# A change to a kernel

A Trainium2 kernel in raw Bass. Each change is traced through the code before it is run; then its result is given, and at the end why.

## The inputs

From the reference program:

~~~python
D_MODEL = 1024
BATCH = 1
SEQ = 1024
DEPTH = 2
GRID_W = 64
CTX_LEN = 256
N_MIXERS = 3
N_MOD = 6
EPS = 1e-6
F32 = jnp.float32
GLA_HEADS = 4
GLA_DK = D_MODEL // 2
GLA_DV = D_MODEL
GLA_HK = GLA_DK // GLA_HEADS
GLA_HV = GLA_DV // GLA_HEADS
GLA_GATE_RANK = 16
GLA_TAU = 16.0
GLA_CHUNK = 64
GLA_IN = 2 * GLA_DK + 2 * GLA_DV
MLA_HEADS = 8
MLA_NOPE = 128
MLA_ROPE = 64
MLA_QK = MLA_NOPE + MLA_ROPE
MLA_V = 128
MLA_Q_RANK = 256
MLA_KV_RANK = 128
MLA_IN = MLA_Q_RANK + MLA_KV_RANK + MLA_ROPE
MLA_QBLOCK = 128
ROPE_THETA = 10000.0
SSM_INNER = 2 * D_MODEL
SSM_HEADDIM = 64
SSM_HEADS = SSM_INNER // SSM_HEADDIM
SSM_STATE = 128
SSM_GROUPS = 4
SSM_CONV = 3
SSM_CHUNK = 64
SSM_BC = SSM_GROUPS * SSM_STATE
SSM_XBC = SSM_INNER + 2 * SSM_BC
SSM_IN = SSM_INNER + SSM_XBC + 2 * SSM_HEADS
FFN_HIDDEN = 2816
FFN_CONV = 3
N_GLA = len(range(0, DEPTH, N_MIXERS))
N_MLA = len(range(1, DEPTH, N_MIXERS))
N_SSM = len(range(2, DEPTH, N_MIXERS))
~~~

The reference program's inputs, by name, type and shape:

~~~text
x: float32 [1, 1024, 1024]
c: float32 [1, 1024]
ctx: float32 [1, 256, 1024]
c_ctx: float32 [1024]
ada_w: float32 [2, 1024, 6144]
ada_b: float32 [2, 6144]
norm_mix_w: float32 [2, 1024]
norm_ffn_w: float32 [2, 1024]
ffn_w_up: float32 [2, 1024, 5632]
ffn_conv_w: float32 [2, 3, 5632]
ffn_conv_b: float32 [2, 5632]
ffn_w_down: float32 [2, 2816, 1024]
gla_w_in: float32 [1, 1024, 3072]
gla_w_g1: float32 [1, 2, 1024, 16]
gla_w_g2: float32 [1, 2, 16, 512]
gla_b_g: float32 [1, 2, 512]
gla_norm_w: float32 [1, 256]
gla_w_out: float32 [1, 1024, 1024]
mla_w_in: float32 [1, 1024, 448]
mla_q_a_norm: float32 [1, 256]
mla_w_uq: float32 [1, 256, 1536]
mla_kv_a_norm: float32 [1, 128]
mla_w_ukv: float32 [1, 128, 2048]
mla_q_norm: float32 [1, 192]
mla_k_norm: float32 [1, 192]
mla_w_out: float32 [1, 1024, 1024]
ssm_w_in: float32 [0, 1024, 5184]
ssm_conv_w: float32 [0, 3, 3072]
ssm_conv_b: float32 [0, 3072]
ssm_dt_bias: float32 [0, 2, 32]
ssm_a_log: float32 [0, 2, 32]
ssm_d: float32 [0, 32]
ssm_norm_w: float32 [0, 2048]
ssm_w_out: float32 [0, 2048, 1024]
~~~

## The kernel

This version passes the check below. Parts that the changes do not touch are left out, as marked.

~~~python
import itertools
from contextlib import ExitStack, contextmanager
import numpy as np
import concourse.bass as bass
from concourse import mybir
F32 = mybir.dt.float32
F32R = mybir.dt.float32r
ACT = mybir.ActivationFunctionType
ALU = mybir.AluOpType
AX = mybir.AxisListType
P = 128
D = 1024
KD = D // P
CTX, SEQ = 256, 1024
T = CTX + SEQ
NT = T // P
EPS = 1e-6
BANK = 512
# ... lines 19 to 21 left out
TAU = 16.0
# ... lines 23 to 35 left out
ALL = ((0, 256), (256, 512), (768, 512))
LATENT = ((CTX, 512), (CTX + 512, 512))
BOTH_SEQ = ((0, CTX, 1), (CTX, T, 0))
LATENT_SEQ = ((CTX, T, 0),)
def lead(groups):
    return BANK - groups[0][1]
def split_passes(w_hi, w_lo, x_hi, x_lo):
    return ((w_hi, x_hi), (w_hi, x_lo), (w_lo, x_hi))
class Chip:
    def __init__(self, nc, ctx):
        self.nc, self.ctx, self.n = nc, ctx, 0
        self.stage_sems = []
        self.ps = ctx.enter_context(nc.psum_tensor("ps", [P, 8, BANK], F32))
        self.psf = self.ps[:, :, :].rearrange("p b n -> p (b n)")
        self.total = self.at("squares_total", 218, [P, T])
    def at(self, name, kb, shape, dt=F32):
        self.n += 1
        return self.nc.alloc_sbuf_tensor_at(f"{name}_{self.n}", shape, dt, offset=int(kb * KB))
# ... lines 54 to 64 left out
    def sems(self, *names):
        return [self.sem(n) for n in names]
class Modulation:
    FIRST, REST0 = 16, 32
    def __init__(self, c, adaw_d):
        self.c, self.adaw_d = c, adaw_d
        c.mod = c.at("mod", 17, [P, 96, 2])
# ... lines 72 to 77 left out
        self.bias = c.at("adab", 99, [P, 96])
    def dot(self, dve, w, n, j, junk):
        return dve.tensor_tensor_reduce(junk, w, self.cond[:, j, :], 1.0, self.bias[:, n:n + 1],
                                        ALU.mult, ALU.add, self.c.mod[:, n, j:j + 1])
    def first(self, block, x, x_d, cond_d, adab_d, normw_d, ones_d):
# ... lines 83 to 85 left out
        bias_in, cond_in, consts_in, cond_set, mod_set, eps_set = c.sems(
# ... lines 87 to 90 left out
        def _(sp):
            sp.dma_start(self.cond[:, :, :], cond_d.broadcast_to([P, 2, D])).then_inc(cond_in, 16)
            sp.dma_start(self.bias[:, :], adab_d).then_inc(bias_in, 16)
# ... lines 94 to 100 left out
                    for dst, src in ((c.ones[:, :], ones_d[0]), (c.normw[:, :, :], normw_d),
                                     (c.ident[:, :], ones_d[1])):
                        act.dma_start(dst, src).then_inc(consts_in, 16)
            act.wait_ge(cond_in, 16)
            act.activation(self.cond[:, :, :], self.cond[:, :, :], ACT.Silu).then_inc(cond_set, 1)
        @block.vector
        def _(dve):
            dve.memset(c.eps[:, :], EPS).then_inc(eps_set, 1)
            dve.memset(c.q_scale[:, 0:GH], GDK ** -0.5).then_inc(eps_set, 1)
            dve.memset(c.q_scale[:, GH:2 * GH], 1.0).then_inc(eps_set, 1)
            dve.wait_ge(bias_in, 16)
            dve.wait_ge(cond_set, 1)
            for n in range(self.FIRST):
                dve.wait_ge(w_in[n], 16)
                for j in range(2):
                    if n:
                        dve.wait_ge(mod_set, 2 * n + j - 1)
                    self.dot(dve, raw[:, n, :], n, j, junk[:, j, :]).then_inc(mod_set, 1)
            dve.wait_ge(mod_set, 2 * self.FIRST)
            dve.wait_ge(consts_in, 48)
        return x_in, consts_in, eps_set
    def later(self, block, blocks, conds, slots, kb, junk, tiles, opened=None):
        c = self.c
        raw = c.at("adaw_ring", kb, [P, slots, D])
        w_in = [c.sem(f"adaw_ring{s}") for s in range(slots)]
        mod_set = c.sem("mod_set")
        ends = list(itertools.accumulate(len(conds(n)) for n in blocks))
        def load(sp, tile):
            if tile == 0 and opened is not None:
                sp.wait_ge(*opened)
            for i in range(tile * len(blocks) // tiles, (tile + 1) * len(blocks) // tiles):
                if i >= slots:
                    sp.wait_ge(mod_set, ends[i - slots])
                sp.dma_start(raw[:, i % slots, :], self.adaw_d[blocks[i]]).then_inc(w_in[i % slots], 16)
        @block.vector
        def _(dve):
            done = 0
            for i, n in enumerate(blocks):
                dve.wait_ge(w_in[i % slots], 16 * (i // slots + 1))
                for j in conds(n):
                    if done:
                        dve.wait_ge(mod_set, done)
                    self.dot(dve, raw[:, i % slots, :], n, j, junk).then_inc(mod_set, 1)
                    done += 1
        return load, (mod_set, ends[-1])
def normalise(c, block, layer, which, x, h_hi, h_lo, kb, first, seqs, total=None, x_in=None, consts_in=None,
              eps_set=None):
# ... lines 148 to 166 stand in the diff
        for k in range(KD if summing else 0):
            if k >= 2:
                act.wait_ge(added, k - 1)
            if x_in is not None:
                act.wait_ge(x_in[k], 16)
            act.activation(wide[:, k % 2, span], x[:, k, span], ACT.Square).then_inc(squared, 1)
        if x_in is None:
            act.wait_ge(summed, 1)
        else:
            act.wait_ge(added, KD)
            act.wait_ge(eps_set, 3)
# ... lines 178 to 195 stand in the diff
        dve.scalar_tensor_tensor(gain[:, :, 0:nj], c.mod[:, base + 8:base + 16, 0:nj], 1.0,
                                 c.normw[:, 2 * layer + which, :].unsqueeze(2).broadcast_to([P, KD, nj]),
                                 ALU.add, ALU.mult).then_inc(gain_set, 1)
        for k in range(KD if summing and x_in is None else 0):
            dve.wait_ge(squared, k + 1)
            if k == 0:
# ... lines 202 to 222 stand in the diff
            pe.wait_ge(consts_in, 48)
            for k in range(KD):
# ... lines 225 to 231 stand in the diff
            pe.wait_ge(added, KD)
        for t, m in groups:
            mm = pe.matmul(c.psf[:, pad + t - first:pad + t - first + m], c.ones[:, :], total[:, t:t + m],
                           start=True, stop=True)
        mm.then_inc(summed, 1)
    return lo_set
def weight_tiles(c, kb, kt):
    return (c.at("w_raw", kb, [P, 2, kt, P]), c.at("w_hi", kb + kt, [P, 2, kt, P], F32R),
            c.at("w_lo", kb + 2 * kt, [P, 2, kt, P], F32R))
def place_weights(c, block, w_d, kb, kt, freed):
    raw, w_hi, w_lo = weight_tiles(c, kb, kt)
    w_in, hi_set, split = c.sems("placed_in", "placed_hi_set", "placed_split")
    @block.sync
    def _(sp):
        sp.wait_ge(*freed)
        sp.dma_start(raw[:, :, :, :], w_d[0:2].rearrange("s p k n -> p s k n")).then_inc(w_in, 16)
    @block.gpsimd
    def _(pool):
        pool.wait_ge(w_in, 16)
        for s in range(2):
            pool.tensor_scalar(w_hi[:, s, :, :], raw[:, s, :, :], 1.0, 1.0, ALU.mult, ALU.mult
                               ).then_inc(hi_set, 1)
            pool.wait_ge(hi_set, s + 1)
            pool.tensor_tensor(w_lo[:, s, :, :], raw[:, s, :, :], w_hi[:, s, :, :].bitcast(F32),
                               ALU.subtract).then_inc(split, 1)
    return raw, w_hi, w_lo
def project(c, block, w_d, tiles, kt, x_hi, x_lo, groups, kb, evacuate, on="scalar", beside=None,
            squares=None, ready=None, tokens=None, load_more=None, placed=None):
    raw, w_hi, w_lo = placed or weight_tiles(c, kb, kt)
    have = 0 if placed is None else 1
    hi_set, split, done, read, squared, summed = c.sems(
        "w_hi_set", "w_split", "tile_done", "tile_read", "squared", "squares_added")
    copied = [c.sem(f"copied{s}") for s in range(2)]
    span = slice(groups[0][0], T)
    w_in = [c.sem(f"w_in{s}") for s in range(2)]
    n, pad = sum(m for _, m in groups), lead(groups)
    @block.sync
    def _(sp):
        if load_more is not None:
            for m in range(tiles):
                sp.wait_ge(split, m + 1)
                sp.dma_start(raw[:, m % 2, :, :], w_d[m]).then_inc(w_in[m % 2], 16)
                if m:
                    load_more(sp, m - 1)
            load_more(sp, tiles - 1)
            return
# ... lines 278 to 285 left out
    def _(pool):
        pool.sem_inc(split, 2 + 2 * have)
        with pool.Fori(have, tiles // 2, 1) as i:
            for s in range(2):
# ... lines 290 to 292 left out
                pool.tensor_scalar(w_hi[:, s, :, :], raw[:, s, :, :], 1.0, 1.0, ALU.mult,
                                   ALU.mult).then_inc(hi_set, 1)
                pool.wait_ge(hi_set, i * 2 + (s + 1 - 2 * have))
                pool.tensor_tensor(w_lo[:, s, :, :], raw[:, s, :, :],
                                   w_hi[:, s, :, :].bitcast(F32), ALU.subtract).then_inc(split, 1)
    @block.tensor
    def _(pe):
# ... lines 300 to 305 left out
        if ready is not None:
            pe.wait_ge(split, 4)
            for k in range(kt):
                pe.wait_ge(ready, k + 1)
                for s in range(2):
                    for t, m in groups:
                        mm = product(s, k, 3 * s * BANK + pad + t - groups[0][0], t, m)
                    if k == kt - 1:
                        mm.then_inc(done, 1)
        if tokens is not None:
            turn, finished, value = tokens
            def share(g, work):
                t, m = groups[g]
                for s, k in work:
                    mm = product(s, k, 3 * s * BANK + pad + t, t, m)
# ... lines 321 to 326 left out
            for g, (t, m) in enumerate(groups):
# ... lines 328 to 336 left out
        with pe.Fori(0 if ready is None and tokens is None else 1, tiles // 2, 1) as i:
            for s in range(2):
                pe.wait_ge(split, i * 2 + s + 3)
                pe.wait_ge(read, i * 2 + s + 1)
                for t, m in groups:
                    for k in range(kt):
                        mm = product(s, k, 3 * s * BANK + pad + t - groups[0][0], t, m)
                mm.then_inc(done, 1)
    if beside is not None and on == "vector":
        @block.scalar
        def _(act):
# ... lines 348 to 352 left out
            if squares is not None:
                x, sq, _ = squares
                with act.Fori(0, tiles // 2, 1) as i:
                    for s in range(2):
                        m = i * 2 + s
                        act.wait_ge(read, m + 3)
                        act.wait_ge(summed, m + 1)
                        act.activation(sq[:, s, span].unsqueeze(1), x[:, bass.ds(m, 1), span],
                                       ACT.Square).then_inc(squared, 1)
    @engine_of(block, on)
    def _(eng):
        eng.sem_inc(read, 2)
        def tile(i, s):
# ... lines 366 to 368 left out
            evacuate(eng, i * 2 + s, c.psf[:, 3 * s * BANK + pad:3 * s * BANK + pad + n]).then_inc(read, 1)
# ... lines 370 to 373 left out
        else:
            _, sq, total = squares
            def add(m, slot):
                eng.wait_ge(squared, m + 1)
                eng.wait_ge(summed, m + 2)
                eng.tensor_tensor(total[:, span], total[:, span], sq[:, slot, span], ALU.add
                                  ).then_inc(summed, 1)
            eng.sem_inc(summed, 1)
            eng.memset(total[:, span], 0.0).then_inc(summed, 1)
            tile(0, 0)
            with eng.Fori(0, tiles // 2 - 1, 1) as i:
                tile(i, 1)
                add(i * 2, 0)
                tile(i + 1, 0)
                add(i * 2 + 1, 1)
            tile(tiles // 2 - 1, 1)
            add(tiles - 2, 0)
            add(tiles - 1, 1)
# ... lines 392 to 394 left out
def gla_low_rank(c, block, wg1_d, h_hi, h_lo, g1, kb, psum_read):
    nc, pad = c.nc, lead(ALL)
    raw = c.at("wg1", kb, [P, KD, 64])
    w_hi = c.at("wg1_hi", kb + 2, [P, KD, 64], F32R)
    w_lo = c.at("wg1_lo", kb + 4, [P, KD, 64], F32R)
    w_in, hi_set, split, done, ones_set, read = c.sems("wg1_in", "wg1_hi_set", "wg1_split", "g1_done",
# ... lines 401 to 405 left out
    def _(pool):
        pool.memset(g1[:, :], 1.0).then_inc(ones_set, 1)
        pool.wait_ge(w_in, 16)
        pool.tensor_scalar(w_hi[:, :, :], raw[:, :, :], 1.0, 1.0, ALU.mult, ALU.mult).then_inc(hi_set, 1)
        pool.wait_ge(hi_set, 1)
        pool.tensor_tensor(w_lo[:, :, :], raw[:, :, :], w_hi[:, :, :].bitcast(F32),
                           ALU.subtract).then_inc(split, 1)
    @block.tensor
    def _(pe):
        pe.wait_ge(split, 1)
        pe.wait_ge(*psum_read)
        for t, m in ALL:
            for k in range(KD):
                for a, b in split_passes(w_hi, w_lo, h_hi, h_lo):
                    mm = pe.matmul(c.psf[0:64, pad + t:pad + t + m], a[:, k, :], b[:, k, t:t + m],
                                   start=(k == 0 and a is w_hi and b is h_hi),
# ... lines 422 to 424 left out
    def _(act):
        act.wait_ge(done, 1)
        act.wait_ge(ones_set, 1)
        for q in (0, 32):
            act.activation(g1[q:q + RANK, :], c.psf[q:q + RANK, pad:pad + T], ACT.Copy).then_inc(read, 1)
def first_value_weights(c, block, wvr_d, w_read, ring_read):
# ... lines 431 to 434 left out
    w_in, hi_set, split = c.sems("wvr0_in", "wvr0_hi_set", "wvr0_split")
# ... lines 436 to 440 left out
    def _(pool):
        pool.wait_ge(w_in, 16)
        pool.wait_ge(*ring_read)
        pool.tensor_scalar(w_hi[:, 0, :, :], raw[:, 0, :, :], 1.0, 1.0, ALU.mult, ALU.mult).then_inc(hi_set, 1)
        pool.wait_ge(hi_set, 1)
        pool.tensor_tensor(w_lo[:, 0, :, :], raw[:, 0, :, :], w_hi[:, 0, :, :].bitcast(F32),
                           ALU.subtract).then_inc(split, 1)
# ... lines 448 to 459 left out
def gla_values(c, wvr_d, vr_d, h_hi, h_lo, modulate, weights, gates, g1, w2_d, tree_d):
# ... lines 461 to 464 left out
    hi_set, split, done, read, small, tree_set = c.sems("wvr_hi_set", "wvr_split", "vr_done", "vr_read", "w2_in",
# ... lines 466 to 468 left out
    g1_copied, gate_done, gate_read, neg_set, exp_set, log_set, lg_set, lgh_set, lg_split = c.sems(
        "g1_copied", "gate_done", "gate_read", "neg_set", "exp_set", "log_set", "lg_set", "lgh_set", "lg_split")
    tree_in = c.sem("tree_in")
    GATE = 7 * BANK
# ... lines 473 to 475 left out
    with c.stage() as block:
        load_more, modulated = modulate.later(block, range(48, 96), lambda n: (0, 1) if n < 64 else (0,), 3, 77,
                                              c.psf[:, 6 * BANK:8 * BANK], tiles)
# ... lines 479 to 491 left out
        def _(pool):
            pool.sem_inc(split, 3)
            for m in range(1, tiles):
# ... lines 495 to 498 left out
                pool.tensor_scalar(w_hi[:, s, :, :], raw[:, s, :, :], 1.0, 1.0, ALU.mult,
                                   ALU.mult).then_inc(hi_set, 1)
                pool.wait_ge(hi_set, m)
                pool.tensor_tensor(w_lo[:, s, :, :], raw[:, s, :, :],
                                   w_hi[:, s, :, :].bitcast(F32), ALU.subtract).then_inc(split, 1)
# ... lines 504 to 507 left out
        def _(pe):
            def tokens(i, s, t):
                u = s * NT + t
                pe.wait_ge(read, i * (2 * NT) + u + 1)
                for k in range(KD):
                    for a, b in split_passes(h_hi, h_lo, w_hi, w_lo):
                        mm = pe.matmul(c.ps[:, u % RING, 0:W], a[:, k, t * P:(t + 1) * P],
                                       b[:, s, k, :], start=(k == 0 and a is h_hi and b is w_hi),
                                       stop=(k == KD - 1 and a is h_lo))
# ... lines 517 to 523 left out
            for s in range(2):
                pe.wait_ge(split, last * 2 + s + 3)
                for t in range(NT):
                    tokens(last, s, t)
                    if s == 1 and t in (2, 4):
# ... lines 529 to 535 left out
                        pe.matmul(c.psf[:, GATE:GATE + BANK], gates.g1s[32 * d:32 * d + RANK + 1, :],
# ... lines 537 to 539 left out
        def _(act):
# ... lines 541 to 551 left out
            def gate_copy(d):
# ... lines 553 to 555 left out
                act.activation(gates.x[:, :], c.psf[:, GATE:GATE + BANK], ACT.Copy).then_inc(gate_read, 1)
            def gate_log(d):
                act.wait_ge(neg_set, d + 1)
                act.activation(gates.lg[:, :], gates.lg[:, :], ACT.Exp).then_inc(exp_set, 1)
                act.wait_ge(exp_set, d + 1)
                act.activation(gates.lg[:, :], gates.lg[:, :], ACT.Ln, bias=1.0).then_inc(log_set, 1)
            def gate_high(d):
                act.wait_ge(lg_set, d + 1)
                act.activation(gates.lg_hi[:, d, :], gates.lg[:, :], ACT.Copy).then_inc(lgh_set, 1)
            with act.Fori(0, tiles // 4, 1) as i:
                for u in range(2 * NT):
                    tokens(i, u, ACT.Copy)
# ... lines 568 to 570 left out
            for u in range(2 * NT):
                tokens(last, u, ACT.Silu)
                if u == NT:
                    for d in range(2):
                        act.activation(gates.g1s[32 * d:32 * d + 32, :],
                                       g1[32 * d:32 * d + 32, d * P:(d + 1) * P], ACT.Copy
# ... lines 577 to 585 left out
        def _(dve):
            for d in range(2):
# ... lines 588 to 593 left out
                dve.scalar_tensor_tensor(gates.lg[:, :], gates.x[:, :], 0.0, gates.lg[:, :], ALU.min,
                                         ALU.subtract).then_inc(lg_set, 1)
                dve.wait_ge(lgh_set, d + 1)
                dve.tensor_tensor(gates.lg_lo[:, d, :], gates.lg[:, :], gates.lg_hi[:, d, :].bitcast(F32),
                                  ALU.subtract).then_inc(lg_split, 1)
def gla_scan(c, qk, v, o, g1, gates, mask_d, w2_d, vr_d):
# ... lines 600 to 611 left out
    (w2_in, mask_in, v_first, v_rest, g1_copied, gate_done, abs_set, exp_set, log_set, lg_set, lgh_set, lg_split,
     e_done, e_set, q_set, fade_set, k_set, tree_done, turned, kt_set, cleared, picked, o_done, o_added,
     ks_done, s_set) = c.sems(
# ... lines 615 to 617 left out
    E_PS, TREE_PS, DIAG_PS, O_PS, KS_PS, GATE_PS = 0, 2 * BANK, 4 * BANK, 5 * BANK, 6 * BANK, 7 * BANK
    TURN_PS = DIAG_PS + P
    gate_ps = c.psf[:, GATE_PS:GATE_PS + BANK]
# ... lines 621 to 640 left out
    with c.stage() as block:
# ... lines 642 to 662 left out
        def _(pe):
# ... lines 664 to 673 left out
            def decay(s, u):
# ... lines 675 to 677 left out
                for t in range(0, NBLK * P, BANK):
                    for n, a in enumerate((lg_hi, lg_lo)):
                        mm = pe.matmul(c.psf[:, E_PS + t:E_PS + t + BANK], a[:, d, h * P:(h + 1) * P],
                                       tree[:, d, t:t + BANK], start=(n == 0), stop=(n == 1))
                mm.then_inc(e_done, 1)
            def products(s, u, chunk):
# ... lines 684 to 688 left out
                at = TREE_PS + u % 2 * BANK
# ... lines 690 to 758 left out
        def _(act):
            act.preload_act_table_set("natural_log_exp_and_others")
            def fading(s, u):
# ... lines 762 to 764 left out
                act.activation(fade[:, u % 4:u % 4 + 1], e[:, u % 2, last:last + 1], ACT.Copy
                               ).then_inc(fade_set, 1)
            def keep_output(s, u, chunk):
                d, h = divmod(u, GH)
                act.wait_ge(o_done, s * U + (u + 3))
                act.activation(o[:, bass.ds(chunk[d], 1), h * GDV:(h + 1) * GDV],
                               c.psf[:, O_PS:O_PS + GDV].unsqueeze(1), ACT.Copy).then_inc(o_added, 1)
# ... lines 772 to 781 left out
            def gate_log(s, d):
                act.wait_ge(abs_set, s * 2 + (d + 1))
                act.activation(decayed_log[:, :], decayed_log[:, :], ACT.Exp, scale=-1.0).then_inc(exp_set, 1)
                act.wait_ge(exp_set, s * 2 + (d + 1))
                act.activation(decayed_log[:, :], decayed_log[:, :], ACT.Ln, bias=1.0).then_inc(log_set, 1)
            def gate_high(s, d):
# ... lines 788 to 790 left out
                act.activation(lg_hi[:, d, :], gate_ps, ACT.Copy).then_inc(lgh_set, 1)
            def decay(s, u):
# ... lines 793 to 797 left out
                act.activation(e[:, u % 2, :], c.psf[:, E_PS:E_PS + NBLK * P], ACT.Exp,
                               scale=1.0 / TAU).then_inc(e_set, 1)
# ... lines 800 to 833 left out
        def _(dve):
# ... lines 835 to 844 left out
            def gate_low(s, d):
                dve.wait_ge(lgh_set, s * 2 + (d + 1))
                dve.tensor_tensor(lg_lo[:, d, :], gate_ps, lg_hi[:, d, :].bitcast(F32),
                                  ALU.subtract).then_inc(lg_split, 1)
# ... lines 849 to 908 left out
def gla_finish(c, block, o, y_hi, y_lo, gnorm_d, vr_d):
# ... lines 910 to 916 left out
    small, squared, logged, rs_set, normed, gated, turned, hi_set, lo_set = c.sems(
# ... lines 918 to 933 left out
    def _(act):
        act.preload_act_table_set("natural_log_exp_and_others")
        act.sem_inc(squared, GH)
        def sums(i, s):
# ... lines 938 to 940 left out
            for h in range(GH):
                act.wait_ge(squared, t * GH + (h + 1))
                act.activation(junk[:, h, :].unsqueeze(1), o[:, bass.ds(t, 1), h * GDV:(h + 1) * GDV],
                               ACT.Square, accum_out=ms[:, s, h:h + 1]).then_inc(squared, 1)
            act.wait_ge(squared, t * GH + 2 * GH)
            act.wait_ge(normed, t * GH + GH)
            act.activation(rs[:, s, :], ms[:, s, :], ACT.Ln, scale=1.0 / GDV, bias=c.eps[:, :]
                           ).then_inc(logged, 1)
            act.wait_ge(logged, t + 1)
            act.activation(rs[:, s, :], rs[:, s, :], ACT.Exp, scale=-0.5).then_inc(rs_set, 1)
        def high(i, s):
            t = i * 2 + s
            for half in range(2):
                act.wait_ge(turned, t * 2 + (half + 5))
                act.activation(y_hi[:, 4 * half:4 * half + 4, bass.ds(t * P, P)],
                               c.ps[:, 6 + half, :].rearrange("p (k t) -> p k t", t=P),
                               ACT.Copy).then_inc(hi_set, 1)
        tiles(act, sums, high)
    @block.vector
    def _(dve):
        dve.sem_inc(gated, 2)
        dve.sem_inc(lo_set, 2)
# ... lines 963 to 976 left out
        def low(i, s):
            t = i * 2 + s
            for half in range(2):
                at = slice(4 * half, 4 * half + 4)
                dve.wait_ge(hi_set, t * 2 + (half + 1))
                dve.tensor_tensor(y_lo[:, at, bass.ds(t * P, P)],
                                  c.ps[:, 6 + half, :].rearrange("p (k t) -> p k t", t=P),
                                  y_hi[:, at, bass.ds(t * P, P)].bitcast(F32), ALU.subtract
                                  ).then_inc(lo_set, 1)
        tiles(dve, norm, low)
    def turn(pe, t):
# ... lines 988 to 990 left out
        for half in range(2):
            pe.wait_ge(lo_set, t * 2 + (half + 1))
# ... lines 993 to 997 left out
def ffn(c, block, layer, h_hi, h_lo, resid, groups, seqs, wup_d, conv_d, wdn_d, out_d, ready):
    nc = c.nc
    first = groups[0][0]
    n = T - first
    span = slice(first, T)
# ... lines 1003 to 1014 left out
    (small, dn_in, up_hi_set, up_split, dn_hi_set, dn_split, up_done, u_read, dn_done, added, centred, tap,
     silu_set, mult_set, hi_set, lo_set, tap0) = c.sems(
# ... lines 1017 to 1036 left out
    def _(sp):
# ... lines 1038 to 1044 left out
        if out_d is not None:
            for m in range(KD):
                sp.wait_ge(added, (FT - 1) * ND + G * (m + 1) + 2)
                sp.dma_start(out_d[:, m, :], resid[:, m, CTX:T]).then_inc(stored, 16)
            sp.wait_ge(stored, 16 * KD)
    @block.gpsimd
    def _(pool):
        pool.sem_inc(up_split, 2)
        pool.sem_inc(dn_split, 1)
        with pool.Fori(0, FT // 2, 1) as i:
            for s in range(2):
# ... lines 1056 to 1072 left out
                pool.tensor_tensor(dn_lo[:, s, :], dn_raw[:, :], dn_hi[:, s, :].bitcast(F32),
                                   ALU.subtract).then_inc(dn_split, 1)
    @block.tensor
    def _(pe):
        pe.sem_inc(up_done, 2)
        pe.sem_inc(dn_done, 2 * ND)
        def down(f, s, j):
            m, (t, w) = j // G, groups[j % G]
            pe.wait_ge(added, f * ND + (j + 1))
# ... lines 1082 to 1101 left out
        def body(pe, f, s, with_down):
# ... lines 1103 to 1105 left out
            for half in range(2):
# ... lines 1107 to 1109 left out
                for t, w in groups:
                    for k in range(KD):
# ... lines 1112 to 1114 left out
                        while j < ND and place[j] == step:
                            if j == 0:
                                pe.wait_ge(lo_set, f + 1)
# ... lines 1118 to 1123 left out
        pe.wait_ge(lo_set, FT + 1)
# ... lines 1125 to 1128 left out
    def _(act):
        act.wait_ge(small, 16)
        def centre(f, half):
            act.wait_ge(up_done, f * 2 + (half + 3))
            act.activation(y[:, half, span], u(half), ACT.Identity,
                           scale=cw[:, bass.ds(f * 8 + (half * 4 + 1), 1)],
                           bias=cw[:, bass.ds(f * 8 + (half * 4 + 3), 1)]).then_inc(centred, 1)
        with act.Fori(0, FT // 2, 1) as i:
            for s in range(2):
                f = i * 2 + s
                act.wait_ge(lo_set, f + 1)
                centre(f, 0)
                act.wait_ge(u_read, f * 2 + 3)
                act.activation(y[:, 0, span], y[:, 0, span], ACT.Silu).then_inc(silu_set, 1)
# ... lines 1143 to 1145 left out
                act.activation(act_hi[:, s, span], y[:, 0, span], ACT.Copy).then_inc(hi_set, 1)
    @block.vector
    def _(dve):
        dve.sem_inc(u_read, 2)
        dve.sem_inc(added, 2)
        dve.sem_inc(lo_set, 1)
        dve.wait_ge(small, 16)
        C = 2 * len(seqs)
        def convolve(f, half):
# ... lines 1155 to 1161 left out
            for q, (a, b, _) in enumerate(seqs):
                dve.wait_ge(tap, f * (2 * len(seqs)) + (half * len(seqs) + q + 1))
# ... lines 1164 to 1170 left out
        def add(f, j):
            m, (t, w) = j // G, groups[j % G]
            if j == 0:
                dve.wait_ge(added, f * ND + 2)
# ... lines 1175 to 1178 left out
            ).then_inc(added, 1)
        def body(dve, f, s, with_down):
# ... lines 1181 to 1183 left out
            dve.wait_ge(lo_set, f + 1)
# ... lines 1185 to 1193 left out
            dve.tensor_tensor(y[:, 0, span], y[:, 0, span], y[:, 1, span], ALU.mult).then_inc(mult_set, 1)
            dve.wait_ge(hi_set, f + 1)
            dve.tensor_tensor(act_lo[:, s, span], y[:, 0, span], act_hi[:, s, span].bitcast(F32),
                              ALU.subtract).then_inc(lo_set, 1)
# ... lines 1198 to 1200 left out
HALF = SEQ // 2
HK = KD // 2
SEVEN_BANKS = (4, 0, 5, 3, 1, 4, 2)
SLOTS = 3
def seven_ffn(c, block, layer, resid, wup_d, conv_d, wdn_d, out_d, holes):
    span = slice(CTX, T)
    base = layer * 48 + 24
# ... lines 1208 to 1213 left out
    rstd, w21 = c.at("rstd", 201, [P, SEQ]), c.at("w21", 205, [P, HK, HALF])
# ... lines 1215 to 1222 left out
    gain = c.at("gain", 20.75, [P, KD, 1])
# ... lines 1224 to 1226 left out
    (small, gain_set, summed, logged, rstd_set, scaled, differed, x_hi_set, x_split) = c.sems(
        "small", "gain_set", "summed", "logged", "rstd_set", "scaled", "differed", "x_hi_set", "x_split")
    (sums, w_hi_set, w_split, dn_in, dn_hi_set, dn_split, product_done, p1_set, mixed, centred, tap, u_read,
     silu_set, mult_set, hi_set, lo_set, dn_done, added, stored, edge) = c.sems(
# ... lines 1231 to 1246 left out
    def _(sp):
# ... lines 1248 to 1250 left out
        sp.wait_ge(rstd_set, 1)
# ... lines 1252 to 1259 left out
        if out_d is not None:
            for m in range(KD):
                sp.wait_ge(added, (FT - 1) * ND + 2 * (m + 1) + 2)
                sp.dma_start(out_d[:, m, :], resid[:, m, span]).then_inc(stored, 16)
            sp.wait_ge(stored, 16 * KD)
    @block.gpsimd
    def _(pool):
        a11, a12 = raw[:, 0, 0:HK, :], raw[:, 0, HK:KD, :]
        a21, a22 = raw[:, 1, 0:HK, :], raw[:, 1, HK:KD, :]
        def split(f, s, n, source):
# ... lines 1270 to 1274 left out
            pool.tensor_tensor(w_lo, source, w_hi.bitcast(F32), ALU.subtract).then_inc(w_split, 1)
        def body(pool, f, s, with_down):
# ... lines 1277 to 1281 left out
            pool.tensor_tensor(s1[:, :, :], a21, a22, ALU.add).then_inc(sums, 1)
            pool.wait_ge(sums, f * 4 + 1)
            pool.tensor_tensor(s2[:, :, :], s1[:, :, :], a11, ALU.subtract).then_inc(sums, 1)
            pool.wait_ge(sums, f * 4 + 2)
            if not with_down:
                pool.wait_ge(summed, 1)
# ... lines 1288 to 1298 left out
            pool.tensor_tensor(a21, a11, a21, ALU.subtract).then_inc(sums, 1)
            pool.wait_ge(w_split, f * 7 + 3)
            pool.tensor_tensor(s2[:, :, :], a12, s2[:, :, :], ALU.subtract).then_inc(sums, 1)
# ... lines 1302 to 1313 left out
    def _(pe):
# ... lines 1315 to 1317 left out
        mm.then_inc(summed, 1)
        pe.sem_inc(product_done, SLOTS)
        pe.sem_inc(dn_done, 1)
        def down(f, j):
            m, t = j // 2, j % 2 * HALF
            pe.wait_ge(added, f * ND + (j + 1))
# ... lines 1324 to 1327 left out
        def body(pe, f, s, with_down):
            j = 0
            for n in range(7):
# ... lines 1331 to 1340 left out
                for k in range(HK):
# ... lines 1342 to 1348 left out
                    while with_down and j < ND and place[j] == n * HK + k:
                        if j == 0:
                            pe.wait_ge(lo_set, f)
# ... lines 1352 to 1355 left out
        pe.wait_ge(lo_set, FT)
# ... lines 1357 to 1360 left out
    def _(act):
        act.preload_act_table_set("natural_log_exp_and_others")
        act.wait_ge(summed, 1)
        act.activation(rstd[:, :], u(0), ACT.Ln, scale=1.0 / D, bias=c.eps[:, :]).then_inc(logged, 1)
        act.wait_ge(logged, 1)
        act.activation(late, rstd[:, :], ACT.Exp, scale=-0.5).then_inc(rstd_set, 1)
        act.wait_ge(gain_set, 2)
        for k in range(KD):
            act.wait_ge(scaled, k + 1)
            act.activation(x_hi[:, k // HK, k % HK, :], (w11 if k < HK else w21)[:, k % HK, :], ACT.Identity,
                           bias=c.mod[:, base + k, 0:1]).then_inc(x_hi_set, 1)
# ... lines 1372 to 1376 left out
        act.activation(ua[:, :], bank(0), ACT.Copy).then_inc(p1_set, 1)
        for k in range(HK):
            act.activation(x_hi[:, 3, k, :], w11[:, k, :], ACT.Copy).then_inc(x_hi_set, 1)
# ... lines 1380 to 1387 left out
        for k in range(HK):
            act.wait_ge(x_split, 4 * HK + k + 1)
            act.activation(x_hi[:, 6, k, :], w21[:, k, :], ACT.Copy).then_inc(x_hi_set, 1)
        act.wait_ge(small, 16)
        def centre(f, half):
            act.activation(y[:, half, :], u(half), ACT.Identity,
                           scale=cw[:, bass.ds(f * 8 + (half * 4 + 1), 1)],
                           bias=cw[:, bass.ds(f * 8 + (half * 4 + 3), 1)]).then_inc(centred, 1)
# ... lines 1396 to 1398 left out
        def rounded(f, after_downs):
# ... lines 1400 to 1402 left out
            act.activation(act_hi[:, :], late, ACT.Copy).then_inc(hi_set, 1)
        def body(act, f, s, with_down):
            if with_down:
                value(f - 1)
                act.wait_ge(product_done, f * 7 + (1 + SLOTS))
                act.activation(ua[:, :], bank(0), ACT.Copy).then_inc(p1_set, 1)
# ... lines 1409 to 1417 left out
    def _(dve):
        dve.scalar_tensor_tensor(gain[:, :, :], c.mod[:, base + KD:base + 2 * KD, 0:1], 1.0,
                                 c.normw[:, 2 * layer + 1, :].unsqueeze(2), ALU.add, ALU.mult).then_inc(gain_set, 1)
        dve.tensor_tensor(shift[:, :, :], c.mod[:, base + HK:base + KD, 0:1], c.mod[:, base:base + HK, 0:1],
                          ALU.subtract).then_inc(gain_set, 1)
        dve.sem_inc(added, 2)
        def scale(k, half):
            into = ((w11, w12) if k < HK else (w21, w22))[half]
            dve.scalar_tensor_tensor(into[:, k % HK, :], resid[:, k, CTX + half * HALF:CTX + (half + 1) * HALF],
                                     gain[:, k, 0:1], late[:, half * HALF:(half + 1) * HALF], ALU.mult, ALU.mult
                                     ).then_inc(scaled, 1)
        def low(n, k, source, bias):
            dve.wait_ge(x_hi_set, n * HK + k + 1)
            dve.scalar_tensor_tensor(x_lo[:, n, k, :], source[:, k, :], bias, x_hi[:, n, k, :].bitcast(F32),
                                     ALU.add, ALU.subtract).then_inc(x_split, 1)
# ... lines 1433 to 1436 left out
        def first_sum(f):
            dve.wait_ge(p1_set, f + 1)
            dve.wait_ge(product_done, f * 7 + (2 + SLOTS))
            dve.tensor_tensor(bank(1), bank(1), ua[:, :], ALU.add).then_inc(mixed, 1)
        def second_sum(f):
            dve.wait_ge(product_done, f * 7 + (3 + SLOTS))
            dve.wait_ge(mixed, f * 7 + 1)
            dve.tensor_tensor(ua[:, :], bank(2), ua[:, :], ALU.add).then_inc(mixed, 1)
        def third_sum(f):
            dve.wait_ge(product_done, f * 7 + (4 + SLOTS))
            dve.wait_ge(mixed, f * 7 + 2)
            dve.tensor_tensor(ub[:, :], bank(3), ua[:, :], ALU.add).then_inc(mixed, 1)
        def gate_sum(f):
            dve.wait_ge(product_done, f * 7 + (5 + SLOTS))
            dve.wait_ge(mixed, f * 7 + 3)
            dve.tensor_tensor(bank(4), bank(4), ub[:, :], ALU.add).then_inc(mixed, 1)
        def value_sums(f):
            dve.wait_ge(product_done, f * 7 + (6 + SLOTS))
            dve.tensor_tensor(ua[:, :], bank(5), ua[:, :], ALU.add).then_inc(mixed, 1)
            dve.wait_ge(mixed, f * 7 + 5)
            dve.tensor_tensor(bank(3), bank(3), ua[:, :], ALU.add).then_inc(mixed, 1)
        dve.wait_ge(gain_set, 2)
        dve.wait_ge(rstd_set, 1)
# ... lines 1460 to 1468 left out
        dve.wait_ge(scaled, 2 * KD)
        dve.wait_ge(x_split, HK)
        dve.tensor_tensor(w11[:, :, :], w12[:, :, :], w11[:, :, :], ALU.subtract).then_inc(differed, 1)
# ... lines 1472 to 1480 left out
        dve.tensor_tensor(w12[:, :, :], w22[:, :, :], w12[:, :, :], ALU.subtract).then_inc(differed, 1)
# ... lines 1482 to 1486 left out
        dve.tensor_tensor(w21[:, :, :], e2[:, :, :], w21[:, :, :], ALU.subtract).then_inc(differed, 1)
# ... lines 1488 to 1494 left out
        def add(f, j):
            m, t = j // 2, CTX + j % 2 * HALF
            dve.wait_ge(dn_done, f * ND + (j + 2))
            dve.scalar_tensor_tensor(
                resid[:, m, t:t + HALF], c.ps[:, 6 + j % 2, :], c.mod[:, gate + m, 0:1],
                resid[:, m, t:t + HALF], ALU.mult, ALU.add).then_inc(added, 1)
# ... lines 1501 to 1558 left out
def gla_layer(c, a, x0):
    h_hi = c.at("h0_hi", 101, [P, KD, T], F32R)
    h_lo = c.at("h0_lo", 141, [P, KD, T], F32R)
    qk = c.at("qk", 21, [P, 2 * GH, T])
    g1 = c.at("g1", 213, [64, T])
    def keep(act, m, ps):
        return act.activation(qk[:, bass.ds(m, 1), :], ps.unsqueeze(1), ACT.Copy,
                              scale=c.q_scale[:, bass.ds(m, 1)])
# ... lines 1567 to 1589 left out
def add_projection(c, block, w_d, y_hi, y_lo, resid, groups, seqs, layer, kb, load, total, ready=None,
                   tokens=None, placed=None):
    first = groups[0][0]
    added = c.sem("resid_added")
# ... lines 1594 to 1603 left out
    project(c, block, w_d, KD, KD, y_hi, y_lo, groups, kb, evacuate, on="vector", beside=load,
            squares=(resid, sq, total), ready=ready, tokens=tokens, placed=placed)
def ffn_layer(c, a, layer, resid, first, out_d=None):
    groups, seqs = (ALL, BOTH_SEQ) if first == 0 else (LATENT, LATENT_SEQ)
    h_hi = c.at("hf_hi", 21, [P, KD, T], F32R)
    h_lo = c.at("hf_lo", 61, [P, KD, T], F32R)
# ... lines 1610 to 1632 left out
def mla_latents(c, block, raw, cq_hi, cq_lo, ckv, ckv_hi, ckv_lo, k_pe, pe_sq, consts):
    nc = c.nc
    sq = c.at("sq", 21, [P, 4, T])
    total = c.at("total", 41, [P, 2, T])
    rstd = c.at("rstd", 51, [P, 2, T])
    full = c.at("full", 61, [P, 2, T])
    turn = c.at("turn", 71, [P, T])
    qa, kva, norms, half, fold, rope = consts
    squared, summed, logged, rstd_set, full_set, hi_set, lo_set, rotated, folded, copied = c.sems(
# ... lines 1642 to 1646 left out
    def _(act):
        for j in range(4):
            act.activation(sq[:, j, :], raw[:, j, :], ACT.Square).then_inc(squared, 1)
        for n, (at, width) in enumerate(((A, Q_RANK), (B, P))):
            act.wait_ge(summed, n + 1)
            act.activation(total[:, n, :], c.psf[:, at:at + T], ACT.Ln, scale=1.0 / width,
                           bias=c.eps[:, :]).then_inc(logged, 1)
# ... lines 1654 to 1703 left out
PREPARE = {0: (("w", 0),), 5: (("k", 0),), 6: (("k", 1),), 7: (("k", 2),), 8: (("k_sum", 0),),
# ... lines 1705 to 1712 left out
def attention(c, block, a, cq_hi, cq_lo, ckv, ckv_hi, ckv_lo, k_pe, pe_sq, rope, norms, o2, latents):
# ... lines 1714 to 1733 left out
    rstd = c.at("rstd", 211, [P, T])
# ... lines 1735 to 1739 left out
    MAX, NEG, SUM, INV, LOG, QR = range(6)
# ... lines 1741 to 1763 left out
    squared = [piece for steps in PREPARE.values() for piece in steps if piece[0] in ("q", "q_pe")]
# ... lines 1765 to 1973 left out
    def _(act):
# ... lines 1975 to 2010 left out
        def exponential(h, t):
# ... lines 2012 to 2014 left out
            act.activation(p[:, t % 2, :], c.psf[:, S_PS[t % 2]:S_PS[t % 2] + T], ACT.Exp,
                           scale=stats[:, QR, t:t + 1], bias=stats[:, NEG, t:t + 1],
# ... lines 2017 to 2151 left out
def mla_layer(c, a, resid):
    h_hi = c.at("h1_hi", 21, [P, KD, T], F32R)
    h_lo = c.at("h1_lo", 61, [P, KD, T], F32R)
# ... lines 2155 to 2181 left out
def split_outputs(c, block, o2, y_hi, y_lo):
    hi_set, lo_set = c.sems("y_hi_set", "y_lo_set")
# ... lines 2184 to 2202 left out
def tree_constants():
# ... lines 2204 to 2206 left out
    for level in range(LEVELS):
        size = P >> level
        edge = t // size * size + size // 2 - 1
        low, high = np.minimum(t, edge), np.maximum(t, edge)
# ... lines 2211 to 2225 left out
    at = np.arange(SEQ)
# ... lines 2227 to 2306 left out
~~~

## The check

Each version is built for the chip and then run in the instruction-level simulator with its race detector on. The run must end, and the outputs must be finite and agree with the reference within bounds. A version can fail by a data race, a semaphore race, a deadlock, NaN or inf, wrong values, a read of memory that it has not written, or a refusal by the build. The simulator fills memory that was never written with NaN and refuses most reads of bytes that still belong to an earlier tile.

## Change 1, to the kernel above

~~~diff
--- before.py
+++ after.py
@@ -148,19 +148,22 @@
     nc = c.nc
     n = T - first
     span = slice(first, T)
-    wide = c.at("wide", kb, [P, 2, T])
-    full = c.at("full", kb + 10, [P, 2, T])
+    wide = c.at("wide", kb, [P, 3, T])
     summing = total is None
     if summing:
         total = c.at("total", kb + 20, [P, T])
     rstd = c.at("rstd", kb + 25, [P, T])
     gain = c.at("gain", 20.75, [P, KD, 2])
-    gain_set, squared, added, summed, logged, rstd_set, scaled, shifted, hi_set, lo_set = c.sems(
-        "gain_set", "squared", "added", "summed", "logged", "rstd_set", "scaled", "shifted",
-        "hi_set", "lo_set")
+    gain_set, squared, added, summed, logged, rstd_set, scaled, hi_set, low_first, lo_set = c.sems(
+        "gain_set", "squared", "added", "summed", "logged", "rstd_set", "scaled", "hi_set", "low_first",
+        "lo_set")
+    ns = len(seqs)
     base = layer * 48 + which * 24
     groups = ALL if first == 0 else LATENT
     pad = lead(groups)
+    latent_rstd = c.psf[:, 6 * BANK:6 * BANK + SEQ]
+    def root(a, b):
+        return rstd[:, a:b] if b <= CTX else latent_rstd[:, a - CTX:b - CTX]
     @block.scalar
     def _(act):
         act.preload_act_table_set("natural_log_exp_and_others")
@@ -178,18 +181,15 @@
         act.activation(total[:, span], c.psf[:, pad:pad + n], ACT.Ln, scale=1.0 / D,
                        bias=c.eps[:, :]).then_inc(logged, 1)
         act.wait_ge(logged, 1)
-        act.activation(rstd[:, span], total[:, span], ACT.Exp, scale=-0.5).then_inc(rstd_set, 1)
+        if first < CTX:
+            act.activation(rstd[:, first:CTX], total[:, first:CTX], ACT.Exp, scale=-0.5).then_inc(rstd_set, 1)
+        act.activation(latent_rstd, total[:, CTX:T], ACT.Exp, scale=-0.5).then_inc(rstd_set, 1)
         act.wait_ge(gain_set, 1)
         for k in range(KD):
-            act.wait_ge(scaled, k + 1)
-            if k >= 2:
-                act.wait_ge(lo_set, k - 1)
-            for a, b, j in seqs:
-                act.activation(full[:, k % 2, a:b], wide[:, k % 2, a:b], ACT.Identity,
-                               scale=gain[:, k, j:j + 1],
-                               bias=c.mod[:, base + k, j:j + 1]).then_inc(shifted, 1)
-            act.wait_ge(shifted, len(seqs) * (k + 1))
-            act.activation(h_hi[:, k, span], full[:, k % 2, span], ACT.Copy).then_inc(hi_set, 1)
+            for q, (a, b, j) in enumerate(seqs):
+                act.wait_ge(scaled, ns * k + q + 1)
+                act.activation(h_hi[:, k, a:b], wide[:, k % 3, a:b], ACT.Identity,
+                               bias=c.mod[:, base + k, j:j + 1]).then_inc(hi_set, 1)
     @block.vector
     def _(dve):
         nj = len(seqs)
@@ -202,21 +202,27 @@
                 dve.tensor_copy(total[:, span], wide[:, 0, span]).then_inc(added, 1)
             else:
                 dve.wait_ge(added, k)
-                dve.tensor_tensor(total[:, span], total[:, span], wide[:, k % 2, span],
+                dve.tensor_tensor(total[:, span], total[:, span], wide[:, k % 3, span],
                                   ALU.add).then_inc(added, 1)
         def scale(k):
-            if k >= 2:
-                dve.wait_ge(shifted, len(seqs) * (k - 1))
-            dve.tensor_tensor(wide[:, k % 2, span], x[:, k, span], rstd[:, span],
-                              ALU.mult).then_inc(scaled, 1)
-        dve.wait_ge(rstd_set, 1)
+            if k >= 3:
+                dve.wait_ge(lo_set, k - 2)
+                if ns > 1:
+                    dve.wait_ge(low_first, k - 2)
+            for a, b, j in seqs:
+                dve.scalar_tensor_tensor(wide[:, k % 3, a:b], x[:, k, a:b], gain[:, k, j:j + 1], root(a, b),
+                                         ALU.mult, ALU.mult).then_inc(scaled, 1)
+        dve.wait_ge(rstd_set, 2 if first < CTX else 1)
+        dve.wait_ge(gain_set, 1)
         scale(0)
         for k in range(KD):
             if k + 1 < KD:
                 scale(k + 1)
-            dve.wait_ge(hi_set, k + 1)
-            dve.tensor_tensor(h_lo[:, k, span], full[:, k % 2, span],
-                              h_hi[:, k, span].bitcast(F32), ALU.subtract).then_inc(lo_set, 1)
+            for q, (a, b, j) in enumerate(seqs):
+                dve.wait_ge(hi_set, ns * k + q + 1)
+                low = dve.scalar_tensor_tensor(h_lo[:, k, a:b], wide[:, k % 3, a:b], c.mod[:, base + k, j:j + 1],
+                                               h_hi[:, k, a:b].bitcast(F32), ALU.add, ALU.subtract)
+                low.then_inc(lo_set if q == ns - 1 else low_first, 1)
     @block.tensor
     def _(pe):
         if x_in is not None:
@@ -225,7 +231,7 @@
                 pe.wait_ge(squared, k + 1)
                 for t, m in groups:
                     mm = pe.matmul(c.psf[:, pad + t - first:pad + t - first + m], c.ones[:, :],
-                                   wide[:, k % 2, t:t + m], start=(k == 0), stop=(k == KD - 1))
+                                   wide[:, k % 3, t:t + m], start=(k == 0), stop=(k == KD - 1))
                 mm.then_inc(added, 1)
             return
         if summing:
~~~

### Trace

1. The diff, hunk by hunk.
 - Hunk 1: `wide` grows from two slots to three (`[P, 3, T]`), `full` goes, semaphores `scaled`/`shifted` become `scaled`/`low_first`, and `latent_rstd` names PSUM banks 6 and 7. `root(a, b)` picks SBUF `rstd` or PSUM.
 - Hunk 2: the ACT exponential is split into a context part (SBUF) and a latent part (PSUM). The per-k loop writes `h_hi` straight from `wide[:, k % 3, a:b]` with a bias.
 - Hunk 3: the DVE sum of squares reads `wide[:, k % 3, span]`. `scale` uses slot k % 3 with gain and root. The low part is computed per sequence.
 - Hunk 4: the PE sum of squares reads `wide[:, k % 3, t:t + m]`.

2. Space for `wide`. T = 1280 fp32 is 5120 bytes, or 5 KiB per slot. Three slots cover kb to kb+15, and `total` starts at kb+20. Slot 2 is kb+10 to kb+15, the first half of the old `full`. No new byte is claimed.

3. PSUM use. With ALL, `pad` is 512 - 256 = 256, so the sums occupy columns 256 to 1535, banks 0 to 2. With LATENT, `pad` is 0 and n is 1024, banks 0 and 1. `latent_rstd` is columns 3072 to 4095, banks 6 and 7. The two ranges share no bank. `Modulation.later` gets banks 6 and 7 as junk in `gla_values`; which stages hold `normalise` beside such a user is in left-out lines, so nothing is concluded from them.

4. Operand legality. ACT writes fp32 to PSUM. The DVE `scale` takes `x` from SBUF and one tensor input from PSUM for the latent part, with `gain` as a [P, 1] scalar. The Trainium skill's PSUM page allows a VectorE instruction at most one tensor input from PSUM, so this holds. The low op takes `wide` and `h_hi`, both SBUF, with a [P, 1] scalar from `c.mod`. All APs start at partition 0.

5. Does `rstd_set` count correctly? With first = 0, ACT posts two increments and DVE waits for 2. With first = 256 it posts one and DVE waits for 1. `gain_set` reaches 1 from the DVE gain op, and DVE now waits for it before `scale(0)`.

6. The ring in the second phase, with ns = 2. `scale(0)` posts `scaled` 1 and 2, and `scale(1)` posts 3 and 4. ACT at k=0 waits for 1, then 2, and posts `hi_set` 1 and 2; DVE's low waits match. `scale(3)` reuses slot 0: it waits for `lo_set` 1 and `low_first` 1, which come from low(0). It is issued in the trip k=2, after low(0) and low(1), so nothing blocks. `scale(7)` waits for 5 of each, from low(4), issued long before. ACT's read of the slot precedes `hi_set`, which low(k-3) waited for, so the overwrite is ordered too. At k=7 ACT waits for `scaled` 16, and DVE posts 2*8 = 16.

7. Removed waits: ACT's `lo_set, k - 1` guarded `full`, which no longer exists. `shifted` guarded `wide` against ACT reads, and the waits in step 6 take that over. `low_first` is awaited only for ring reuse. A consumer waiting on `lo_set` sees only the q = 1 increment; the consumers' waits are largely unprinted, and the question stays open.

8. The first phase: who fills the slots that the sums now read? The squares are written by the printed ACT line between hunks 1 and 2, which no hunk touches:
 `act.activation(wide[:, k % 2, span], x[:, k, span], ACT.Square).then_inc(squared, 1)`.
 Its guard is `if k >= 2: act.wait_ge(added, k - 1)`. The readers are now `wide[:, k % 3, t:t + m]` on PE and `wide[:, k % 3, span]` on DVE. The line numbers fit: 167 to 177 are unchanged, and hunk 2 opens at 178.

9. The loop by hand, PE path (`x_in` given, the first normalisation).
 - k=0: ACT writes slot 0, PE reads slot 0. Match.
 - k=1: ACT writes slot 1, PE reads slot 1. Match.
 - k=2: ACT waits for `added` 1 and writes slot 0. PE waits for `squared` 3 and reads slot 2.
 - k=3: ACT writes slot 1, PE reads slot 0, holding the square of k=2.
 - k=4: ACT writes slot 0, PE reads slot 1.
 - k=7: ACT writes slot 1, PE reads slot 1.
 Slots agree only for k = 0, 1, 6 and 7.

10. Has anything written slot 2 before PE's k=2 trip? In this function the only writers of `wide` are the Square line, with slots 0 and 1, and DVE `scale`, which comes after `rstd_set`. `rstd_set` follows `added` = KD, so `scale(2)` is far later. In the first call nothing under the name `wide` has filled kb+10 to kb+15. Whether another buffer of the opening stage overlaps those bytes depends on kb and addresses that are left out. If none does, the matmul reads never-written bytes, filled with NaN.

11. Does a race come first? ACT's write at k=4 to slot 0 waits for `added` 3, meaning PE trips 0 to 2 are finished. PE's k=3 trip reads slot 0 and nothing orders it against that write, so a data race exists as well. The same happens in slot 1 with ACT's k=5 write against PE's k=4 read. Both lie behind PE's k=2 trip, because `added` 3 is posted by that trip's own matmul. Up to that point every write is ordered: ACT's k=2 write to slot 0 follows `added` 1, and its k=3 write to slot 1 follows `added` 2.

12. The DVE path (`x_in` None, summing) has the same mismatch: `wide[:, k % 3, span]` at k=2 reads slot 2 while the square sits in slot 0. It is reached only after the first normalisation. Calls that pass `total` skip both loops.

13. Weighing. The second phase is sound on its printed waits. The square writer still uses two slots while its readers use three. On every schedule the third matmul trip of the first normalisation reads slot 2 before this function has written it. The unordered slot 0 pair comes one trip later and ranks second. The forecast is a failure by a read of never-written memory, with a race report or a NaN report as the less likely forms.

Verdict before the run: it reads memory that it has not written, or goes out of bounds (chance of passing: 2 in 100).

### Result

The version read memory that it had not written, or went out of bounds.

~~~text
RuntimeError: Attempt to read data for sbuf tensor wide_47_188 (id: 22) accessed memory that's uninitialized
~~~

## Trying a fix

Step 10 found this fault. The `wide` tensor in the message, `wide_47_188`, fits its third trip, `squared` 3, where the reader takes slot 2. The message gives no slot or engine. The Square line must use the readers' `k % 3`; returning them to two slots would undo the change.

~~~diff
--- before.py
+++ after.py
@@ -173,5 +173,5 @@
             if x_in is not None:
                 act.wait_ge(x_in[k], 16)
-            act.activation(wide[:, k % 2, span], x[:, k, span], ACT.Square).then_inc(squared, 1)
+            act.activation(wide[:, k % 3, span], x[:, k, span], ACT.Square).then_inc(squared, 1)
         if x_in is None:
             act.wait_ge(summed, 1)
~~~

Every square now lands in the slot that PE or DVE reads. The kept wait for `added` k - 1 covers trip k - 2, while reuse of a slot needs only trip k - 3 finished, so it is stricter than required. The new risk is space: slot 2 is now written in the first phase, earlier than `full` was, and a left-out buffer may still live there. The consumers of `lo_set` are a smaller risk. Chance of passing: 80 in 100.

The patched version passed the check.

The run confirms that writer and readers now agree, and that neither the earlier write to slot 2 nor the waits on `lo_set` fail the check; it was not run on a chip. The patch cures the fault. The try's "returning them to two slots would undo the change" is too strong: only the readers' indices would go back, and the later three-slot ring would stay. For reuse of the slots alone, a wait for `added` k - 2 from k = 3 on would be enough.

## Why change 1 failed

The deciding rule, that each reader must use its writer's slot, comes from the code; the check on uninitialised reads comes from the message. Before the change all sides used `k % 2`, and ACT's wait for `added` k - 1 guarded reuse, since trip k - 2, the slot's last reader, posts that count. On a chip the sum would take stale bytes from slot 2 for k=2 and k=5 and wrong squares for k=3 and k=4, so the norm would be wrong (not run).

The trace in hindsight. The forecast was right. Steps 8 and 9 decided it, by setting the unchanged Square line beside its new readers. The message bears on step 10's doubt about another buffer overlapping slot 2: bytes of a `wide` counted as unwritten, and slot 2 is the only slot read before its write. That this `wide` is the first call's is inferred, since the message names no call and the calls are left out. Step 12's order of calls rests on left-out lines. The second fault, in step 11, is real in the code: ACT's k=4 write waits for `added` 3, while PE's k=3 read of slot 0 posts `added` 4. The patched version lacks it, because the k=4 write goes to slot 1, whose last reader is the k=1 trip, which posts `added` 2.

To carry over. When a buffer's slot count changes and it serves two phases, list every writer and reader in each phase and check that the slot indices agree and that each reuse wait covers the slot's last reader, including lines outside the diff.
